# A change to a kernel

A Trainium2 kernel in Tile. Each change is traced through the code before it is run; then its result is given, and at the end why.

## The inputs

From the reference program:

~~~python
D_MODEL = 1024
BATCH = 1
SEQ = 256
DEPTH = 1
ATT_HEADS = 8
ATT_HEAD_DIM = 128
ATT_WIDTH = ATT_HEADS * ATT_HEAD_DIM
MOBA_BLOCK = 256
MOBA_TOPK = 3
Q_CHUNK = 128
ROPE_THETA = 500000.0
ROPE_DIM = ATT_HEAD_DIM // 4
GDN_HEADS = 8
GDN_KDIM = 128
GDN_VDIM = 128
GDN_KWIDTH = GDN_HEADS * GDN_KDIM
GDN_VWIDTH = GDN_HEADS * GDN_VDIM
CONV_WIDTH = 4
GDN_CHUNK = 64
EPS = 1e-6
NEG = -1e30
IN_SPLITS = [ATT_WIDTH, ATT_WIDTH, ATT_WIDTH, ATT_WIDTH,
             GDN_KWIDTH, GDN_KWIDTH, GDN_VWIDTH, GDN_VWIDTH,
             GDN_HEADS, GDN_HEADS,
             D_MODEL, D_MODEL]
IN_COLS = int(sum(IN_SPLITS))
IN_OFFSETS = [int(o) for o in np.cumsum(IN_SPLITS)[:-1]]
PLE_DIM = 256
MLA_HEADS = 8
MLA_NOPE_DIM = 64
MLA_ROPE_DIM = 32
MLA_V_DIM = 64
Q_LORA_RANK = 384
KV_LORA_RANK = 256
SB_HEADS = 8
SB_HEAD_DIM = 64
MLA_WIDTH = MLA_HEADS * MLA_V_DIM
SB_WIDTH = SB_HEADS * SB_HEAD_DIM
MIX_WIDTH = MLA_WIDTH + SB_WIDTH
ROPE_THETA_2 = 10000.0
Q_BLOCK = 128
def setup_inputs(seed=0):
    out = dict(first_inputs(seed))
    for name, value in second_inputs(seed + 1).items():
        if name != "x":
            out[name + "_2"] = value
    return out
def setup_inputs(seed=0):
    import zlib
    import numpy as np
    out = dict(_drawn_inputs(seed))
    spreads = {}
    factors = {'b_router_2': 2.797, 'b_gu_2': 8.0, 'b_dn_2': 8.0, 'g_ple_2': 22.497}
    for name, (base, spread) in spreads.items():
        noise = np.random.default_rng([zlib.crc32(name.encode()), seed]).standard_normal(out[name].shape)
        drawn = base * np.exp(spread * noise) if base else spread * noise
        out[name] = __import__('jax').numpy.asarray(drawn.astype(out[name].dtype))
    for name, factor in factors.items():
        out[name] = (out[name] * factor).astype(out[name].dtype)
    return out
~~~

## The kernel

This version passes the check below. Parts that the changes do not touch are left out, as marked.

~~~python
from contextlib import ExitStack
import concourse.bass as bass
import concourse.tile as tile
from concourse import mybir
from concourse._compat import with_exitstack
F32 = mybir.dt.float32
F32R = mybir.dt.float32r
I32 = mybir.dt.int32
U32 = mybir.dt.uint32
AF = mybir.ActivationFunctionType
ALU = mybir.AluOpType
AX = mybir.AxisListType
P = 128
S = 256
D = 1024
NEG = -1e30
EPS = 1e-6
LEVELS = (2, 4, 8, 16, 32, 64)
def _consts():
    import numpy as np
    r = np.arange(P)[:, None]
    c = np.arange(P)[None, :]
# ... lines 23 to 52 left out
_CARR, _COFF = _consts()
@with_exitstack
def tile_net(ctx: ExitStack, tc: tile.TileContext, a: dict, dbg=None):
    nc = tc.nc
    V, A, G, T, SY = nc.vector, nc.scalar, nc.gpsimd, nc.tensor, nc.sync
    dbg = dbg or {}
    cst = ctx.enter_context(tc.tile_pool(name="cst", bufs=1))
    st = ctx.enter_context(tc.tile_pool(name="st", bufs=1))
    sm = ctx.enter_context(tc.tile_pool(name="sm", bufs=4))
    hres = cst.tile([P, 2, D], F32, name="hres")
# ... lines 63 to 65 left out
    ctab = [cst.tile([P, cuts[i + 1] - cuts[i]], F32, name=f"C{i}") for i in range(2)]
    SY.dma_start(ctab[0], a["const"][:, :cuts[1]])
    def cc(k):
        o, n = _COFF[k]
        i = max(i for i in range(3) if cuts[i] <= o)
        return ctab[i][:, o - cuts[i]:o - cuts[i] + n]
    ident = cc("ident")
    RAW, HL = 3, 2
# ... lines 74 to 76 left out
    def slots():
        return sum(n_ for _, _, n_ in raws)
    def load(src, kc, n, pool=None, rows="(k p) n -> p k n"):
# ... lines 80 to 88 left out
        raw = pool.tile([P, 2048], F32, name=name, bufs=nb)
        SY.dma_start(raw[:, :kc * n].rearrange("p (k n) -> p k n", k=kc), src.rearrange(rows, p=P))
        return raw
    def piece(src, kc, n, raw=None, by=None):
        if raw is None:
            raw = load(src, kc, n)
        i = count[1] % sum(n_ for _, n_ in parts)
        count[1] += 1
        pool, nb = parts[0] if i < parts[0][1] else parts[1]
        hi = pool.tile([P, 2048], F32R, name="whi", bufs=nb)
        lo = pool.tile([P, 2048], F32R, name="wlo", bufs=nb)
        m = kc * n
        split(hi[:, :m], lo[:, :m], raw[:, :m], by)
        v = lambda t: t[:, :m].rearrange("p (k n) -> p k n", k=kc)
        return v(hi), v(lo)
    def rows_piece(W, i, pool=None):
        nh, k0 = i // 2, (i % 2) * 4
        return load(W[k0 * P:(k0 + 4) * P, nh * 512:(nh + 1) * 512], 4, 512, pool)
    def proj_rows(pp, w, W, xh, xl, evac, raw=(), wide=2, name="pm"):
        pcs = []
        for i in range(4):
# ... lines 110 to 113 left out
            else:
                pcs.append([])
                for q in range(2):
                    h_ = w.tile([P, 2, 512], F32R, name="w4")
                    l_ = w.tile([P, 2, 512], F32R, name="w4")
                    split(h_, l_, r_[:, q * 1024:(q + 1) * 1024].rearrange("p (k n) -> p k n", k=2))
                    pcs[-1] += [(h_[:, k], l_[:, k]) for k in range(2)]
        for t in range(2):
            ts = slice(t * P, (t + 1) * P)
            for nh in range(2):
                ps = pp.tile([P, 512], F32, name=name)
# ... lines 125 to 130 left out
    def proj_tok_g(pp, w, xh, xl, nk, n, evac, raw=None):
        ps = [pp.tile([P, 512], F32, name="pm") for _ in range(2)]
# ... lines 133 to 147 left out
    def proj_tok_first(pp, w, xh, xl, n, evac, between, raw=(None, None)):
        step = 2048 // n
        pcs = [piece(w[k0 * P:min(k0 + step, 8) * P], min(step, 8 - k0), n, raw[k0 // step]) for k0 in (0, step)]
        for t in range(2):
            ts = slice(t * P, (t + 1) * P)
            ps = pp.tile([P, 512], F32, name="pm")
# ... lines 154 to 161 left out
    def proj_T_g(pp, w, xh, xl, nk, evac, raw=None):
        ps = [pp.tile([P, 512], F32, name="pm") for _ in range(2)]
# ... lines 164 to 179 left out
    def drain(g):
        for _ in g:
            pass
    def proj_tok(*x):
        drain(proj_tok_g(*x))
    def proj_T(*x):
        drain(proj_T_g(*x))
# ... lines 187 to 206 left out
    class Pool:
        def __init__(self, pool, **bufs):
            self.pool, self.bufs = pool, bufs
        def tile(self, shape, dt, name):
            return self.pool.tile(shape, dt, name=name, bufs=self.bufs[name])
    class Pair:
        def __init__(self, w):
            self.t = [w.tile([P, 4, S], F32R, name="w4") for _ in range(2)]
        def __getitem__(self, key):
            _, c, sl = key if len(key) == 3 else (*key, slice(None))
            return self.t[c // 4][:, c % 4, sl]
        def part(self, c0, n, sl=slice(None)):
            assert c0 // 4 == (c0 + n - 1) // 4
            return self.t[c0 // 4][:, c0 % 4:c0 % 4 + n, sl]
    class Room:
        def __init__(self):
            t = st.tile([P, 2048], F32R, name="raw", bufs=RAW)
            self.t = t.rearrange("p (c s) -> p c s", c=8)
        def __getitem__(self, key):
            return self.t[key]
        def part(self, c0, n, sl=slice(None)):
            return self.t[:, c0:c0 + n, sl]
    class View:
        def __init__(self, pair, c0):
            self.p, self.c0 = pair, c0
        def __getitem__(self, key):
            return self.p[(key[0], key[1] + self.c0) + tuple(key[2:])]
    def rsqrt(ss, n, scale, eps, name):
        t = sm.tile([P, 16], F32, name="rs_t")
        r = sm.tile([P, 16], F32, name=name)
        V.tensor_scalar(t[:, :n], ss, scale, eps, ALU.mult, ALU.add)
        G.tensor_tensor(r[:, :n], t[:, :n], cc("nhalf")[:, :n], ALU.pow)
        return r
    def transpose(out, in_):
        k = in_.shape[0]
        T.transpose(out, in_, ident[:k, :k])
    def bc(ap, n):
        return ap[:, :, None].broadcast_to([ap.shape[0], ap.shape[1], n])
    def bm(ap, n):
        return ap[:, None, :].broadcast_to([ap.shape[0], n, ap.shape[1]])
    def split(hi, lo, src, by=None):
        A.copy(hi, src)
        (by or V).tensor_tensor(lo, src, hi.bitcast(F32), ALU.subtract)
    vT = cst.tile([P, 8 + P], F32, name="vT")
    voff = {"pre_norm_w": 0}
    v0 = cst.tile([8, P], F32, name="vrow0")
    SY.dma_start(v0, a["pre_norm_w"].rearrange("o (c p) -> (o c) p", p=P))
    SY.dma_start(hres[:, 1], xsrc[:, 1])
    def vec(n, i=0):
        return vT[:, voff[n] + i:voff[n] + i + 1]
    def vecs(n, i, k):
        return vT[:, voff[n] + i:voff[n] + i + k]
    def norm_T(wk, pm, x, gname, xh, xl, tiles=(0, 1)):
        us = {}
        for t in tiles:
            ss = sm.tile([P, 1], F32, name="n_ss")
            u = us[t] = wk.tile([P, D], F32, name="w4")
# ... lines 264 to 266 left out
        for t in tiles:
            for b in range(2):
                ps = pm.tile([P, 4, P], F32, name="pm")
                for j in range(4):
                    transpose(ps[:, j], us[t][:, (4 * b + j) * P:(4 * b + j + 1) * P])
                uT = wk.tile([P, 4, P], F32, name="w2")
# ... lines 273 to 275 left out
    def softmax_T(wk, pm, heads, qT, kT, scale, normalise, res):
        rsum = sm.tile([P, 2, 4], F32, name="sf_r")
        p1 = wk.tile([P, 4, 256], F32, name="w4")
        p0 = wk.tile([P, 4, 256], F32, name="w4")
        for t in range(2):
# ... lines 281 to 283 left out
            ssum = sm.tile([P, 4], F32, name="sf_s")
            mx = sm.tile([P, 4], F32, name="sf_m")
            for b in range(t + 1):
                ps = pm.tile([P, per, kn], F32, name="pm")
# ... lines 288 to 301 left out
        PT = []
        dst = [wk.tile([P, 4, P], F32, name="w2") for _ in range(3)]
        for i, (pr, k0) in enumerate(((p0, 0), (p1, 0), (p1, P))):
            ps = pm.tile([P, 4, P], F32, name="pm")
# ... lines 306 to 311 left out
    def rope(wk, dst, src, cos2, sin2, nh):
        t1 = wk.pool.tile([P, 8, 32], F32, name="rp1", bufs=2)[:, :nh]
        t2 = wk.pool.tile([P, 8, 32], F32, name="rp2", bufs=2)[:, :nh]
        V.tensor_tensor(t1, src, bm(cos2, nh), ALU.mult)
        V.tensor_tensor(t2[:, :, 0:16], src[:, :, 16:32], bm(sin2[:, 0:16], nh), ALU.mult)
        V.tensor_tensor(t2[:, :, 16:32], src[:, :, 0:16], bm(sin2[:, 16:32], nh), ALU.mult)
        V.tensor_tensor(dst, t1, t2, ALU.add)
    keep = Pool(ctx.enter_context(tc.tile_pool(name="keep", bufs=1)), w4=4)
    ORDER = "01kstvo"
    cp = ctx.enter_context(ExitStack())
    pp = cp.enter_context(tc.tile_pool(name="pp", bufs=4, space=bass.MemoryType.PSUM))
    with ExitStack() as c1:
        wk = c1.enter_context(tc.tile_pool(name="wk", bufs=1))
        pm = c1.enter_context(tc.tile_pool(name="ps", bufs=4, space=bass.MemoryType.PSUM))
        NB = {"w4": 18, "w2": 16, "w1": 4}
# ... lines 327 to 329 left out
        ps = pm.tile([P, P], F32, name="pm")
# ... lines 331 to 335 left out
        ctab.append(wk.tile([P, cuts[3] - cuts[2]], F32, name="C2"))
# ... lines 337 to 342 left out
        vr = wk.tile([P, P], F32, name="vrow1")
# ... lines 344 to 350 left out
        ps = pm.tile([P, P], F32, name="pm")
        transpose(ps[:, :at], vr[:at])
        V.tensor_copy(vT[:, 8:8 + at], ps[:, :at])
        gdnw = wk.tile([P, 1], F32, name="gdnw")
        V.tensor_scalar(gdnw, vec("gdn_norm_w"), 0.5, None, ALU.mult)
        cos2 = wk.tile([P, 2, 2, 16], F32, name="cos2")
        sin2 = wk.tile([P, 2, 2, 16], F32, name="sin2")
        c2f = cos2.rearrange("p t a b -> p t (a b)")
        s2f = sin2.rearrange("p t a b -> p t (a b)")
        def angles():
            posi = sm.tile([P, 2], I32, name="posi", bufs=1)
            SY.dma_start(posi, a["positions_2"].rearrange("o (t p) -> p (o t)", p=P))
            posf = sm.tile([P, 2], F32, name="posf", bufs=1)
            V.tensor_copy(posf, posi)
            ang = sm.tile([P, 2, 16], F32, name="ang", bufs=1)
            kk = sm.tile([P, 2, 16], F32, name="angk", bufs=1)
            V.tensor_tensor(ang, bc(posf, 16), bm(cc("inv2"), 2), ALU.mult)
            MAGIC = 12582912.0
            TWO_PI = 6.283185307179586
# ... lines 370 to 372 left out
            PI = 3.1415925
# ... lines 374 to 386 left out
        alog = wk.tile([P, 8], F32, name="alog")
        dtb = wk.tile([P, 8], F32, name="dtb")
        SY.dma_start(alog, a["a_log"].broadcast_to([P, 8]))
        SY.dma_start(dtb, a["dt_bias"].broadcast_to([P, 8]))
        bet = wk.tile([P, 2, 8], F32, name="bet")
        gg = wk.tile([P, 2, 8], F32, name="gg")
        expG = wk.tile([P, 2, 8], F32, name="expG")
        nexpG = wk.tile([P, 8], F32, name="nexpG")
        kdf = wk.tile([P, 8], F32, name="kdf")
        hbet = wk.tile([P, 2, 8], F32, name="hbet")
        def decays():
            hi, lo = piece(w_in[:, 8192:8208], 8, 16)
            ps = pp.tile([16, 256], F32, name="pm")
# ... lines 400 to 404 left out
            bt = w.tile([P, 256], F32, name="w1")
            A.copy(bt[:16], ps)
            yield 1.0
            ps = pm.tile([P, 2, 16], F32, name="pm")
# ... lines 409 to 414 left out
            ea = sm.tile([P, 8], F32, name="ea")
            A.activation(ea, alog, AF.Exp)
            sp = sm.tile([P, 2, 8], F32, name="sp")
# ... lines 418 to 423 left out
            ps = pm.tile([P, 4, 8], F32, name="pm")
# ... lines 425 to 427 left out
            Gc = sm.tile([P, 8], F32, name="Gc")
# ... lines 429 to 434 left out
        def conv_half(hh, res):
            for i in range(3):
                cv = w.tile([P, 4, S], F32, name="w4")
                def ev(b, ps, i=i, cv=cv):
                    xpad = wk.tile([P, 2, 260], F32, name="xpad", bufs=2)
# ... lines 440 to 449 left out
                    th = w.tile([P, 2, S], F32, name="w2")
# ... lines 451 to 459 left out
        def four(f):
            ps = pm.tile([P, 4, P], F32, name="pm")
            for j in range(4):
                f(j, ps[:, j])
            return ps
        def heads4(l, r):
            return four(lambda j, o: T.matmul(o, l(j), r(j), start=True, stop=True))
        def gdn_half(hh, cq, ck, cv):
            hs = slice(hh * 4, hh * 4 + 4)
            KQ = [w.tile([P, 4, 2, P], F32, name="w4") for _ in range(2)]
            KT = w.tile([P, 4, S], F32, name="w4")
            vb = w.tile([P, 2, 4, P], F32, name="w4")
            kdec = w.tile([P, 4, P], F32, name="w2")
            MT, QK, TT, Ts = [], [], [], []
            for t in range(2):
                ts = slice(t * P, (t + 1) * P)
                dm = w.tile([P, 4, P], F32, name="w2")
                gl = w.tile([P, 4, P], F32, name="w2")
# ... lines 478 to 484 left out
                for nm, src, sc in (("q", cq, P ** -0.5), ("k", ck, None)):
                    dst = tk[nm] = w.tile([P, 4, P], F32, name="w2")
                    ps = four(lambda j, o: transpose(o, src[:, j, ts]))
                    sq = w.tile([P, 4, P], F32, name="w2")
                    A.activation(sq, ps, AF.Square)
                    ss = sm.tile([P, 4], F32, name="l_ss")
# ... lines 491 to 496 left out
                kb = w.tile([P, 4, P], F32, name="w2")
# ... lines 498 to 507 left out
                mq = w.tile([P, 4, 2, P], F32, name="w4")
                for b in range(2):
                    ps = pm.tile([P, 2, 2, P], F32, name="pm")
# ... lines 511 to 516 left out
                tt = w.tile([P, 4, P], F32, name="w2")
# ... lines 518 to 521 left out
                tn = w.tile([P, 4, P], F32, name="w2")
# ... lines 523 to 526 left out
            for li, s in enumerate(LEVELS):
                ev = [Ts[t].rearrange("p h (b o s) -> p h b o s", o=2, s=s)[:, :, :, 0] for t in range(2)]
                ys, pss = [], []
                for t in range(2):
                    ps = pm.tile([P, 4, 64], F32, name="pm")
                    for j in range(4):
                        T.matmul(ps[:, j], MT[t][:, j], ev[t][:, j], start=True, stop=True)
                    y = w.tile([P, 4, 64], F32, name="w1")
# ... lines 535 to 537 left out
                if s == 64:
                    for t in range(2):
                        ps = pm.tile([P, 4, 64], F32, name="pm")
# ... lines 541 to 544 left out
                for t in range(2):
                    ps = pm.tile([P, 4, 64], F32, name="pm")
# ... lines 547 to 550 left out
                for t in range(2):
                    ps = four(lambda j, o: transpose(o, Ts[t][:, j]))
                    tt = w.tile([P, 4, P], F32, name="w2")
# ... lines 554 to 556 left out
            vn = [w.tile([P, 4, P], F32, name="w2") for _ in range(2)]
            st_ = w.tile([P, 4, P], F32, name="w2")
# ... lines 559 to 564 left out
            o = w.tile([P, 2, 4, P], F32, name="w4")
# ... lines 566 to 568 left out
            R = w.tile([P, 4, P], F32, name="w2")
# ... lines 570 to 581 left out
            oT = w.tile([P, 4, S], F32, name="w4")
            oTb[hh] = oT
            for t in range(2):
                sq = w.tile([P, 4, P], F32, name="w2")
                A.activation(sq, o[:, t], AF.Square)
                ss = sm.tile([P, 4], F32, name="l_ss")
# ... lines 588 to 595 left out
        def attn_proj(hh, tok):
            for i, nm in enumerate("qkv"):
                z = w.tile([P, 2, 4, P], F32, name="w4")
                def ev(t, ps, z=z, nm=nm):
                    p3 = ps.rearrange("p (h d) -> p h d", h=4)
                    A.copy(z[:, t], p3)
                    if nm != "v":
                        rope(w, z[:, t, :, 0:32], p3[:, :, 0:32], cc("cosa")[:, t * 32:t * 32 + 32],
                             cc("sina")[:, t * 32:t * 32 + 32], 4)
                base = i * 1024 + hh * 512
                yield from proj_tok_g(pp, w_in[:, base:base + 512], xh, xl, 8, 512, ev)
                tok[nm] = z
        def attn_half(hh, tok):
            qk = {}
            for nm in "qk":
                d = w.tile([P, 4, S], F32, name="w4")
# ... lines 612 to 618 left out
            PT, _ = res[0]
            oT = w.tile([P, 4, S], F32, name="w4")
# ... lines 621 to 625 left out
            ps = pm.tile([P, 4, P], F32, name="pm")
# ... lines 627 to 631 left out
        def z_half(base, hh, res):
            sz = w.tile([P, 4, S], F32, name="w4")
            def ev(b, ps):
                th = w.tile([P, 2, S], F32, name="w2")
                A.activation(th, ps, AF.Tanh, scale=0.5)
                V.scalar_tensor_tensor(sz[:, 2 * b:2 * b + 2], th, 1.0, ps, ALU.add, ALU.mult)
            yield from proj_T_g(pp, w_in[:, base + hh * 512:base + hh * 512 + 512], xh, xl, 8, ev)
            res.append(sz)
        def gate_half(br, hh, res):
            gt = w.tile([P, 4, S], F32, name="w4")
            def ev(b, ps):
                A.activation(gt[:, 2 * b:2 * b + 2], ps, AF.Tanh, scale=0.5)
            base = 8208 + br * 1024 + hh * 512
            yield from proj_T_g(pp, w_in[:, base:base + 512], xh, xl, 8, ev)
            res.append(gt)
# ... lines 647 to 669 left out
        mg = [w.tile([P, 4, S], F32, name="w4") for _ in range(2)]
# ... lines 671 to 676 left out
                def ev(b, ps, br=br, hh=hh):
                    g = gates[br * 2 + hh][:, 2 * b:2 * b + 2]
                    m = mg[hh][:, 2 * b:2 * b + 2]
                    if br == 0:
                        V.scalar_tensor_tensor(m, g, 1.0, ps, ALU.add, ALU.mult)
                    else:
                        V.scalar_tensor_tensor(g, g, 1.0, ps, ALU.add, ALU.mult)
                        V.tensor_tensor(m, m, g, ALU.add)
# ... lines 685 to 691 left out
        pnw = w.tile([P, D], F32, name="w4")
        SY.dma_start(pnw, a["post_norm_w"].broadcast_to([P, D]))
        oo = [w.tile([P, D], F32, name="w4") for _ in range(2)]
        ssq = sm.tile([P, 2, 2], F32, name="po_ss")
        def ev(t, nh, ps):
            o = oo[t][:, nh * 512:nh * 512 + 512]
            A.copy(o, ps)
            j = w.tile([P, 512], F32, name="w2")
# ... lines 700 to 702 left out
            s1 = sm.tile([P, 1], F32, name="po_s1")
# ... lines 704 to 716 left out
        cq = w.tile([P, 2, 384], F32, name="w4")
        ckv = w.tile([P, 2, 288], F32, name="w4")
        kr = sm.tile([P, 2, 1, 32], F32, name="kr", bufs=1)
        lh = Pair(w)
        ll = Pair(w)
        qtok = [w.tile([P, 8, 96], F32, name="w4") for _ in range(2)]
        ktok = [w.tile([P, 8, 96], F32, name="w4") for _ in range(2)]
        vm = w.tile([P, 2, 8, 64], F32, name="w4")
        om = w.tile([P, 2, 8, 64], F32, name="w4")
        osb = w.tile([P, 2, 8, 64], F32, name="w4")
        def latent(src, n, c0_, gname):
            for t in range(2):
# ... lines 729 to 732 left out
                sq = w.tile([P, 512], F32, name="w2")
                ss = sm.tile([P, 1], F32, name="n_ss")
# ... lines 735 to 739 left out
                ps = pm.tile([P, 4, P], F32, name="pm")
                for j in range(m):
                    transpose(ps[:, j], sq[:, j * P:(j + 1) * P])
                uT = w.tile([P, 4, P], F32, name="w2")
# ... lines 744 to 746 left out
        def lora(g):
            def ev(t, ps):
                p3 = ps.rearrange("p (h d) -> p h d", h=4)
                q3 = qtok[t][:, 4 * g:4 * g + 4]
                A.copy(q3[:, :, 0:64], p3[:, :, 0:64])
                rope(w, q3[:, :, 64:96], p3[:, :, 64:96], c2f[:, t], s2f[:, t], 4)
            yield from proj_tok_g(pp, a["w_uq_2"][0][:, g * 384:(g + 1) * 384], lh, ll, 3, 384, ev)
            def ev2(t, ps):
                p3 = ps.rearrange("p (h d) -> p h d", h=4)
                A.copy(ktok[t][:, 4 * g:4 * g + 4, 0:64], p3[:, :, 0:64])
                A.copy(vm[:, t, 4 * g:4 * g + 4], p3[:, :, 64:128])
            yield from proj_tok_g(pp, a["w_ukv_2"][0][:, g * 512:(g + 1) * 512], View(lh, 4), View(ll, 4), 2, 512, ev2)
        def mla(g):
            qT = w.tile([P, 4, S], F32, name="w4")
            kT = w.tile([P, 4, S], F32, name="w4")
            for src, dst in ((qtok, qT), (ktok, kT)):
                for t in range(2):
                    ps = pm.tile([P, 4, P], F32, name="pm")
# ... lines 765 to 771 left out
            for t in range(2):
                ps = pm.tile([P, 4, 64], F32, name="pm")
# ... lines 774 to 779 left out
        SC = 64 ** -0.5
        uneg = w.tile([P, P], F32, name="w1")
        def stick(g, qsT, ksT):
            sp0 = w.tile([P, 4, S], F32, name="w4")
            sp1 = w.tile([P, 4, P], F32, name="w2")
            ls0 = w.tile([P, 4, S], F32, name="w4")
            ls1 = w.tile([P, 4, P], F32, name="w2")
            zs = []
            for par in range(2):
                rs = slice(64 * par, 64 * par + 64)
                hs = slice(2 * par, 2 * par + 2)
                z0 = pm.tile([P, 2, S], F32, name="pm")
                z1 = pm.tile([P, 2, P], F32, name="pm")
# ... lines 793 to 798 left out
                for z, sp, ls in ((z0, sp0[:, hs], ls0[:, hs]), (z1, sp1[:, hs], ls1[:, hs])):
# ... lines 800 to 802 left out
                    zz = w.tile([P, 2, S], F32, name="w2")[:, :, :z.shape[2]]
# ... lines 804 to 812 left out
            for b in range(2):
                ps = pm.tile([P, 2, S], F32, name="pm")
# ... lines 815 to 819 left out
            ps = pm.tile([P, 4, P], F32, name="pm")
# ... lines 821 to 827 left out
            for t in range(2):
                ps = pm.tile([P, 4, 64], F32, name="pm")
# ... lines 830 to 838 left out
        def out_T(src, t, c0_, gname):
            ts = slice(t * P, (t + 1) * P)
            sf = src[:, t].rearrange("p h d -> p (h d)")
            sq = w.tile([P, 512], F32, name="w2")
            ss = sm.tile([P, 1], F32, name="n_ss")
# ... lines 844 to 846 left out
            ps = pm.tile([P, 4, P], F32, name="pm")
            for j in range(4):
                transpose(ps[:, j], sq[:, j * P:(j + 1) * P])
            uT = w.tile([P, 4, P], F32, name="w2")
# ... lines 851 to 853 left out
        def out_part(t, nh, hi, lo, c0_):
            ts = slice(t * P, (t + 1) * P)
            mh, ml = turned
            ps = acc[2 * t + nh]
            for k in range(4):
                T.matmul(ps, mh[:, c0_ + k, ts], hi[:, k], start=c0_ + k == 0, stop=False)
                T.matmul(ps, mh[:, c0_ + k, ts], lo[:, k], start=False, stop=False)
                T.matmul(ps, ml[:, c0_ + k, ts], hi[:, k], start=False, stop=c0_ + k == 7)
        def out_first():
            while len(ready) < 2:
                yield 0.0
            turned.extend(Pair(keep) for _ in range(2))
            for t in range(2):
                out_T(om, t, 0, "g_out_mla_2")
                yield 0.0
            pcs.extend(piece(None, 4, 512, w_) for w_ in wo[:2])
            acc.extend(pp.tile([P, 512], F32, name="pm") for _ in range(4))
            for t in range(2):
                out_part(t, 0, *pcs[0], 0)
                yield 0.0
        def fill2():
# ... lines 875 to 880 left out
            qsT = w.tile([P, 4, S], F32, name="w4")
            ksT = w.tile([P, 4, S], F32, name="w4")
            yield from proj_T_g(pp, w_in2[:, 672:1184], xh, xl, 8, lambda b, ps: A.activation(qsT[:, 2 * b:2 * b + 2], ps, AF.Copy, scale=SC))
            for c_ in ORDER:
# ... lines 885 to 892 left out
                elif c_ == "v":
                    v_ = w.tile([P, 2, 512], F32, name="w4")
# ... lines 895 to 912 left out
    raw2 = ctx.enter_context(tc.tile_pool(name="raw2", bufs=1))
    raws += [(raw2, "raw", RAW2), (raw2, "whi", 2), (raw2, "wlo", 2), (st, "whi", HL), (st, "wlo", HL)]
    parts.append((raw2, 2))
    NE = 32
    NJ = 15
    wgu = a["w_gu_2"].rearrange("o e d f -> (o e d) f")
    wdn = a["w_dn_2"].rearrange("o e d f -> (o e d) f")
    def pieces(units):
        for i in range(len(units) + 1):
            if i < len(units):
                rs = [p["row"]() for p in units[i]["places"]]
                for k in range(8):
                    for r in rs:
                        yield wgu[bass.ds(r + k * P, P)], 1, 2 * D, "(k p) n -> p k n"
            if i:
                rs = [p["row"]() for p in units[i - 1]["places"]]
                for q in range(4):
                    for r in rs:
                        yield wdn[bass.ds(r + q * 2 * P, 2 * P)], 2, D, "(p k) n -> p k n"
    def ahead_or_none(order):
        for src, kc, m, rows in order:
            return load(src, kc, m, None, rows), kc, m
    def ahead(order, n, pool=None):
        return [(load(src, kc, m, pool, rows), kc, m) for src, kc, m, rows in (next(order) for _ in range(n))]
    def in_register(ap):
        r = []
        def row():
            if not r:
                r.append(nc.values_load(ap, engines=[mybir.EngineType.SP], min_val=0, max_val=NE - 1) * D)
            return r[0]
        return row
    with ExitStack() as c3:
        kp = c3.enter_context(tc.tile_pool(name="kp", bufs=1))
        vm_ = kp.tile([P, 2, NE], F32, name="vm_")
        gate = kp.tile([P, 2, NE], F32, name="gate")
        sel = kp.tile([P, 2, NE], F32, name="sel")
        selp = kp.tile([P, 2, NE], F32, name="selp")
        ov = kp.tile([P, NE], F32, name="ov")
        st0 = kp.tile([P, NE], F32, name="st0")
        ce = kp.tile([P, NE], F32, name="ce")
        cnt = kp.tile([P, NE], F32, name="cnt")
        vo = kp.tile([P, 2], F32, name="vo")
        eidi = kp.tile([P, NE], I32, name="eidi")
        vp = kp.tile([P, 2, NE], F32, name="vp")
        gp = kp.tile([P, 2, NE], F32, name="gp")
        o0 = kp.tile([P, NE], F32, name="o0")
        novi = kp.tile([P, 1], I32, name="novi")
        bguT = kp.tile([P, NE, 16], F32, name="bguT")
        lgs = [kp.tile([P, NE], F32, name="lg", bufs=2) for _ in range(2)]
        m8 = [kp.tile([P, 8], F32, name="m8", bufs=2) for _ in range(2)]
# ... lines 963 to 965 left out
        DBL, NS = 15, 3
        def place(i):
            col = lambda x, y: lambda t: (x if i < NS else y)[:, t, i:i + 1]
            bias = lambda: bguT[:, i]
            v = [col(vm_, vp)] + [lambda t: vo[:, t:t + 1]] * (i == DBL)
            return dict(v=v, g=col(gate, gp), bias=lambda: bguT[:, i],
                        row=(lambda: i * D) if i < NS else in_register(eidi[0:1, i:i + 1]))
        def unit(ps_, i):
            return dict(places=ps_, at=i)
        def kind(b):
            return "pair" if len(b["places"]) == 2 else "double" if len(b["places"][0]["v"]) == 2 else "single"
        def rows_of(b):
            return [(v, p["g"]) for p in b["places"] for v in p["v"]]
        with ExitStack() as c4:
            wk = c4.enter_context(tc.tile_pool(name="wk3", bufs=1))
            pm = c4.enter_context(tc.tile_pool(name="pm3", bufs=4, space=bass.MemoryType.PSUM))
            gmo = wk.tile([P, D], F32, name="gmo")
            SY.dma_start(gmo, a["g_moe_2"].broadcast_to([P, D]))
            brt = wk.tile([P, NE], F32, name="brt")
            SY.dma_start(brt, a["b_router_2"].broadcast_to([P, NE]))
            wr = wk.tile([P, 8, NE], F32, name="wr")
            SY.dma_start(wr, a["w_router_2"][0].rearrange("(k p) e -> p k e", p=P))
            sums = wk.tile([P, 2, P], F32, name="sums")
            SY.dma_start(sums, a["const"][:, cuts[2]:cuts[2] + 2 * P].rearrange("p (a b) -> p a b", a=2))
            ones, ustr = sums[:, 0], sums[:, 1]
            brs = [wk.tile([P, 2 * P], F32, name="br", bufs=2) for _ in range(2)]
            for g in range(2):
                SY.dma_start(brs[g], a["b_gu_2"][0].rearrange("e (q f) -> (e q) f", f=2 * P)[g * P:(g + 1) * P])
            places = [place(i) for i in range(NE)]
            units = [unit(places[:1], 0)]
            for i in range(1, NE):
                if len(units[-1]["places"]) == 1 and len(units) > 1 and DBL not in (i, i - 1):
                    units[-1]["places"].append(places[i])
                else:
                    units.append(unit([places[i]], i))
            order = pieces(units)
            ready = ahead(order, RAW + RAW2 + 4)
            rr, ut = [], []
            us = [wk.tile([P, D], F32, name="u", bufs=2) for _ in range(2)]
            uTs = [wk.tile([P, 8, P], F32, name="uT", bufs=2) for _ in range(2)]
            ssq = sm.tile([P, 2, 2], F32, name="po_ss")
            def turn(t, b):
                hs = slice(b * 512, b * 512 + 512)
                V.tensor_tensor(us[t][:, hs], hres[:, t, hs], gmo[:, hs], ALU.mult)
                ps = pm.tile([P, 4, P], F32, name="pm")
# ... lines 1011 to 1013 left out
                sq = wk.tile([P, 512], F32, name="sq")
                A.activation(sq, hres[:, t, hs], AF.Square, accum_out=ssq[:, t, b:b + 1])
                if b:
                    s1 = sm.tile([P, 1], F32, name="po_s1")
                    V.tensor_tensor(s1, ssq[:, t, 0:1], ssq[:, t, 1:2], ALU.add)
                    rr.append(rsqrt(s1, 1, 1.0 / D, EPS, "n_r"))
            def choose(t):
                lg = lgs[t]
                ps = pm.tile([P, NE], F32, name="pm")
# ... lines 1023 to 1025 left out
                i8 = wk.tile([P, 8], U32, name="i8", bufs=2)
                f8 = wk.tile([P, 8], F32, name="f8", bufs=2)
# ... lines 1028 to 1033 left out
            for g in range(2):
                ps = pm.tile([P, 2, P], F32, name="pm")
# ... lines 1036 to 1054 left out
            ps = pm.tile([P, 3, NE], F32, name="pm")
# ... lines 1056 to 1063 left out
            for t in range(2):
                ut.append(keep.tile([P, D], F32, name="w4"))
                A.activation(ut[t], us[t], AF.Copy, scale=rr[t][:, :1])
        def gates():
            for t in range(2):
                nm = kp.tile([P, 1], F32, name="nm", bufs=2)
                lg = lgs[t]
                V.tensor_scalar(nm, m8[t][:, 0:1], -1.0, None, ALU.mult)
                A.activation(lg, lg, AF.Exp, bias=nm)
                V.tensor_tensor(lg, lg, sel[:, t], ALU.mult)
                sg = kp.tile([P, 1], F32, name="sg", bufs=2)
                V.tensor_reduce(sg, lg, AX.X, ALU.add)
                V.reciprocal(sg, sg)
                V.tensor_scalar(gate[:, t], lg, sg, None, ALU.mult)
            yield
        n0 = kp.tile([P, NE], F32, name="n0")
        def chosen():
            most, mi, mf = kp.tile([P, 8], F32, name="most"), kp.tile([P, 8], U32, name="mi"), kp.tile([P, 1], F32, name="mf")
            x = kp.tile([P, NE], F32, name="x")
# ... lines 1083 to 1094 left out
        def changes():
            V.tensor_scalar(n0, o0, -1.0, 1.0, ALU.mult, ALU.add)
            for src, dst, own in ((vm_, vp, vo), (gate, gp, None)):
                x2 = kp.tile([P, 2, NE], F32, name="x2")
                V.tensor_tensor(x2, src, bm(o0, 2), ALU.mult)
                e = kp.tile([P, 2], F32, name="e", bufs=2)
# ... lines 1101 to 1108 left out
            x3 = wk.tile([P, NE, 16], F32, name="sw", bufs=4)
            V.tensor_tensor(x3, bguT, bc(o0, 16), ALU.mult)
            e = kp.tile([P, 16], F32, name="e16")
            V.tensor_reduce(e, x3.rearrange("p e c -> p c e"), AX.X, ALU.add)
            V.tensor_tensor(x3, bc(o0, 16), bm(bguT[:, DBL], NE), ALU.mult)
            V.tensor_tensor(bguT, bguT, bc(n0, 16), ALU.mult)
            V.tensor_tensor(bguT, bguT, x3, ALU.add)
            V.tensor_copy(bguT[:, DBL], e)
            yield
        def overflow():
            V.tensor_scalar(ov, cnt, 64.0, None, ALU.is_gt)
            V.tensor_tensor(st0, ov, o0, ALU.mult)
            V.scalar_tensor_tensor(ov, cnt, 128.0, ov, ALU.is_gt, ALU.add)
            V.scalar_tensor_tensor(ov, cnt, 192.0, ov, ALU.is_gt, ALU.add)
            V.tensor_tensor(ov, ov, st0, ALU.subtract)
            cs = [ce, kp.tile([P, NE], F32, name="cs")]
            V.tensor_copy(cs[1], ov)
            for i in range(5):
                s_, d_ = cs[(i + 1) % 2], cs[i % 2]
                n = 1 << i
                V.tensor_copy(d_[:, :n], s_[:, :n])
                V.tensor_tensor(d_[:, n:], s_[:, n:], s_[:, :NE - n], ALU.add)
            yield
            V.tensor_copy(novi, ce[:, NE - 1:NE])
            V.tensor_tensor(st0, ce, ov, ALU.subtract)
            yield
        cp.close()
        wk = c3.enter_context(tc.tile_pool(name="wk4", bufs=1))
        ph = c3.enter_context(tc.tile_pool(name="ph", bufs=4, space=bass.MemoryType.PSUM))
        pm = c3.enter_context(tc.tile_pool(name="pm4", bufs=4, space=bass.MemoryType.PSUM))
        def mm(*x_, **y_):
            return tc.keep_in_program_order(T.matmul(*x_, **y_))
        def turn_(out, in_):
            k = in_.shape[0]
            return tc.keep_in_program_order(T.transpose(out, in_, ident[:k, :k]))
        def gather(b):
            vs = [v for v, _ in rows_of(b)]
            nb = len(vs)
            dd = wk.tile([P, 2, 2, 64], F32, name="dd", bufs=1)
            for t in range(2):
                for i in range(nb):
                    V.tensor_scalar(dd[:, t, i], iota, vs[i](t), None, ALU.is_equal)
            b["xs"] = wk.tile([P, 8, P], F32, name="xs", bufs=2)
            n = nb * 64
            yield
            for z in range(2):
                ps = pm.tile([P, 4, P], F32, name="pm")
                for c_ in range(4):
                    ds_ = slice((4 * z + c_) * P, (4 * z + c_ + 1) * P)
                    for t in range(2):
                        mm(ps[:, c_, :n], ut[t][:, ds_], dd[:, t, :nb], start=t == 0, stop=t == 1)
                A.copy(b["xs"][:, 4 * z:4 * z + 4, :n], ps[:, :, :n])
                yield
        def scatter_rows(b):
            dg = wk.tile([P, 2, 2, 64], F32, name="dg", bufs=1)
            rs = rows_of(b)
            for t in range(2):
                for i, (v, g) in enumerate(rs):
                    n = 3 - len(rs)
                    V.tensor_scalar(dg[:, t, i:i + n], bm(iota, n), v(t), g(t), ALU.is_equal, ALU.mult)
            yield
            ps = pm.tile([P, 2, P], F32, name="pm")
            for t in range(2):
                turn_(ps[:, t], dg[:, t].rearrange("p a s -> p (a s)"))
            b["oh"] = wk.tile([P, 2, P], F32R, name="ohT", bufs=3)
            b["gs"] = wk.tile([P, 1], F32, name="gs", bufs=3)
            V.tensor_scalar(b["oh"], ps, 0.0, None, ALU.is_gt)
            V.tensor_reduce(b["gs"], ps.rearrange("p t k -> p (t k)"), AX.X, ALU.add)
            yield
        def activation(b, z):
            kd = kind(b)
            n = 1 if kd == "single" else 2
            m = 8 // n
            if z < n:
                gl = []
                for i in range(2):
                    ps = pm.tile([P, m, 64 * n], F32, name="pm")
                    for c_ in range(m):
                        q, k = (z * m + c_) // 2, c_ % 2
                        h = b["hs"][i][:, q * 2 * P + k:(q + 1) * 2 * P:2]
                        if n == 1:
                            mm(ps[:, c_], h, cc("fold"), start=True, stop=True)
                        else:
                            turn_(ps[:, c_], h)
                    gl.append(ps)
                for i in range(2):
                    ps = gl[i]
                    g = gl[i] = wk.tile([P, m, 64 * n], F32, name="sw", bufs=4)
                    cs = slice(i * 8 + z * m, i * 8 + z * m + m)
                    if kd == "pair":
                        bi = bguT[:, b["at"]:b["at"] + 2, cs].rearrange("p e c -> p c e")
                        bi = bi[:, :, :, None].broadcast_to([P, m, 2, 64])
                        V.tensor_tensor(g.rearrange("p c (e s) -> p c e s", e=2), ps.rearrange("p c (e s) -> p c e s", e=2), bi, ALU.add)
                    else:
                        V.tensor_tensor(g, ps, bc(b["places"][0]["bias"]()[:, cs], 64 * n), ALU.add)
                    if i:
                        V.tensor_scalar(g, g, 7.0, -7.0, ALU.min, ALU.max)
                    else:
                        V.tensor_scalar(g, g, 7.0, None, ALU.min)
                        A.activation(g, g, AF.Silu, scale=1.702)
                g, l = gl
                V.scalar_tensor_tensor(g, l, 1.0, g, ALU.add, ALU.mult)
                act = wk.tile([P, m, 64 * n], F32, name="act", bufs=4)
                A.activation(act, g, AF.Copy, scale=1 / 1.702)
                b["act"].append(act)
                yield
        def gated(b, yp, room):
            b["y"] = yh, yl = [wk.tile([P, D], F32R, name=nm, bufs=nb) for nm, nb in (room or (("yh", 1), ("yl", 1)))]
            for n_ in range(2):
                ns = slice(n_ * 512, n_ * 512 + 512)
                A.activation(yh[:, ns], yp[n_], AF.Copy, scale=b["gs"])
                V.scalar_tensor_tensor(yl[:, ns], yp[n_], b["gs"], yh[:, ns].bitcast(F32), ALU.mult, ALU.subtract)
        def combine(b, tiles=(0, 1)):
            for t in tiles:
                pss = [pm.tile([P, 512], F32, name="pm") for _ in range(2)]
                for nh in range(2):
                    ns = slice(nh * 512, nh * 512 + 512)
                    for i, y in enumerate(b["y"]):
                        mm(pss[nh], b["oh"][:, t], y[:, ns], start=i == 0, stop=i == 1)
                for nh in range(2):
                    o = hres[:, t, nh * 512:nh * 512 + 512]
                    V.tensor_tensor(o, o, pss[nh], ALU.add)
                yield
        def bias_of(ev):
            br = wk.tile([P, 512], F32, name="sw", bufs=4)[:8, :2 * P]
            SY.dma_start(br, a["b_gu_2"][0].rearrange("e (q f) -> e q f", f=2 * P)[bass.ds(ev, 1)].rearrange("o q f -> (o q) f"))
            ps = pm.tile([P, 2, 8], F32, name="pm")
            for k in range(2):
                turn_(ps[:, k], br[:, k::2])
            bi = wk.tile([P, 16], F32, name="bie")
            V.tensor_copy(bi.rearrange("p (q k) -> p k q", k=2), ps)
            return bi
        def run(units, order, ready, more=None, room=None):
            more = more or {}
            n = len(units)
            held = []
            def refill():
                while len(ready) < slots() - 1 - len(held):
                    r = ahead_or_none(order)
                    if r is None:
                        return
                    ready.append(r)
            def nxt():
                if not ready:
                    ready.extend(ahead(order, 1))
                raw, kc, m = ready.pop(0)
                return raw[:, :kc * m].rearrange("p (k n) -> p k n", k=kc)
            def products(kd, outs, chunk, x, ws, z, nchunks, js=(0, 1)):
                for j in js:
                    o = outs[j]
                    sl = slice(j * 512, j * 512 + 512)
                    if kd == "double":
                        mm(o, x(None, chunk), ws[0][:, z, sl], start=chunk == 0, stop=chunk == nchunks - 1)
                        continue
                    for i in range(2):
                        if kd == "pair":
                            c_, w_, zz = chunk, ws[i], z
                            first, last = c_ == 0, c_ == nchunks - 1
                        else:
                            c_ = chunk + i
                            w_, zz = (ws[i], z) if len(ws) == 2 else (ws[0], z + i)
                            first, last = c_ < 2, c_ >= nchunks - 2
                        mm(o[64 * i:64 * i + 64], x(i, c_), w_[:, zz, sl], start=first, stop=last)
            todo = []
            def start(g):
                next(g, None)
                todo.append(g)
            def flush():
                for g in todo:
                    drain(g)
                todo.clear()
            def after(i):
                todo.extend(f(held) for f in more.get(i, ()))
            drain(gather(units[0]))
            after(-1)
            if n > 1:
                start(gather(units[1]))
            flush()
            done = []
            for i in range(n + 1):
                if i < n:
                    b = units[i]
                    kd = kind(b)
                    xs = b["xs"]
                    x = lambda h, c_: xs[:, c_] if h is None else xs[:, c_, 64 * h:64 * h + 64] if kd == "pair" else xs[:, c_, :64]
                    hp = [ph.tile([P, 512], F32, name="ph") for _ in range(4)]
                    k = 0
                    while k < 8:
                        ws = [nxt() for _ in range(1 if kd == "double" else 2)]
                        products(kd, hp, k, x, ws, 0, 8, range(4))
                        refill()
                        k += 2 if kd == "single" else 1
                    b["act"] = []
                    b["hs"] = [wk.tile([P, D], F32, name="hs", bufs=2) for _ in range(2)]
                    for j in (0, 2, 1, 3):
                        (V.tensor_copy if j // 2 else A.copy)(b["hs"][j // 2][:, j % 2 * 512:j % 2 * 512 + 512], hp[j])
                    if i + 2 < n:
                        start(gather(units[i + 2]))
                    sc = scatter_rows(b)
                    next(sc)
                    todo += [activation(b, 0), sc, activation(b, 1)]
                if i:
                    b = units[i - 1]
                    kd = kind(b)
                    act = b["act"]
                    m = 8 // len(act)
                    half = lambda t_, c_: t_[:, c_ % m]
                    x = lambda h, c_: (half(act[c_ // m], c_) if h is None else
                                       half(act[c_ // m], c_)[:, 64 * h:64 * h + 64] if kd == "pair" else half(act[c_ // m], c_))
                    yp = [pm.tile([P, 512], F32, name="pm") for _ in range(2)]
                    for q in range(4):
                        ws = [nxt() for _ in b["places"]]
                        for z in range(0, 2, 2 if kd == "single" else 1):
                            products(kd, yp, 2 * q + z, x, ws, z, 8)
                        refill()
                    gated(b, yp, room)
                    if i == n:
                        done.append(b)
                    else:
                        todo.append(combine(b))
                flush()
                after(i)
            flush()
            return done[0]
        def load_biases(held):
            bdn.extend(wk.tile([P, 512], F32, name="bdn", bufs=2) for _ in range(2))
            for nh in range(2):
                nc.gpsimd.dma_start(bdn[nh][:NE], a["b_dn_2"][0][:, nh * 512:nh * 512 + 512])
            yield
        def biases(held):
            gT = wk.tile([P, 2, P], F32, name="gT")
            ps = pm.tile([P, 2, P], F32, name="pm")
            for t in range(2):
# ... lines 1342 to 1344 left out
            for nh in range(2):
                for t in range(2):
                    ns = slice(nh * 512, nh * 512 + 512)
                    ps = pm.tile([P, 512], F32, name="pm")
# ... lines 1349 to 1352 left out
        def blocks(held):
            nov.append(nc.values_load(novi[0:1, 0:1], min_val=0, max_val=NJ))
            yield
        def further():
# ... lines 1357 to 1359 left out
            with tc.If(nov[0] > 0):
                with tc.For_i(0, nov[0]) as jv:
                    ji = wk.tile([P, 2], I32, name="ji")
                    cur = wk.tile([P, 2, 2], F32, name="cur")
                    oh = wk.tile([P, NE], F32, name="oh")
                    x1 = wk.tile([P, NE], F32, name="x1")
                    bs = wk.tile([P, 2], F32, name="bs")
                    jf = wk.tile([P, 1], F32, name="jf")
# ... lines 1368 to 1393 left out
        def load_embed(held):
            held.append(1)
            pt = wk.tile([P, 2, 256], F32, name="bdn", bufs=2)
            nc.gpsimd.dma_start(pt, a["p_2"][0, 0].rearrange("(t p) d -> p t d", p=P))
            emb.extend((load(a["w_ple_proj_2"][0], 2, D), pt))
            yield
        def embed(held):
            w_, pt = emb
            ps = pm.tile([P, 2, 2, P], F32, name="pm")
# ... lines 1403 to 1405 left out
            pT = wk.tile([P, 2, S], F32, name="sw", bufs=4)
# ... lines 1407 to 1409 left out
            pv.extend(keep.tile([P, D], F32, name="w4") for _ in range(2))
            for t in range(2):
                for nh in range(2):
                    ps = pm.tile([P, 512], F32, name="pm")
# ... lines 1414 to 1418 left out
        first = [lambda held, g=g: g() for g in (chosen, gates, changes, overflow)]
        last = run(units, order, ready, {-1: first, 2: [load_biases], 3: [biases], 4: [blocks], len(units) - 4: [load_embed], len(units) - 3: [embed]})
        if "h3" in dbg:
            SY.dma_start(dbg["h3"].rearrange("(t p) d -> p t d", p=P), hres)
# ... lines 1423 to 1428 left out
        gf = wk.tile([P, D], F32, name="xs", bufs=2)
# ... lines 1430 to 1432 left out
        ssq = sm.tile([P, 2, 2], F32, name="po_ss")
        rr = []
        def total(t):
            s1 = sm.tile([P, 1], F32, name="po_s1")
            V.tensor_tensor(s1, ssq[:, t, 0:1], ssq[:, t, 1:2], ALU.add)
            return rsqrt(s1, 1, 1.0 / D, EPS, "n_r")
        for t in range(2):
            ts = slice(t * P, (t + 1) * P)
            drain(combine(last, (t,)))
            for b in range(2):
                ps = pm.tile([P, 4, P], F32, name="pm")
                for j in range(4):
                    transpose(ps[:, j], hres[:, t, (4 * b + j) * P:(4 * b + j + 1) * P])
                uT = wk.tile([P, 4, P], F32, name="sw", bufs=4)
                V.tensor_tensor(uT, ps, bc(vecs("g_ple_2", 4 * b, 4), P), ALU.mult)
                split(xh.part(4 * b, 4, ts), xl.part(4 * b, 4, ts), uT)
            for b in range(2):
                sg = wk.tile([P, 512], F32, name="sw", bufs=4)
# ... lines 1451 to 1454 left out
        ssq = sm.tile([P, 2, 2], F32, name="po_ss")
        og = {}
        def ev(t, nh, ps):
            ns = slice(nh * 512, nh * 512 + 512)
            o = hres[:, t, ns]
            sg = wk.tile([P, 512], F32, name="sw", bufs=4)
# ... lines 1461 to 1464 left out
            og[nh] = wk.tile([P, D], F32, name="hs", bufs=2)[:, :512]
# ... lines 1466 to 1477 left out
_INS = ["x", "pre_norm_w", "w_in", "conv_w", "a_log", "dt_bias", "gdn_norm_w", "w_branch_a", "w_branch_b", "w_out",
# ... lines 1479 to 1481 left out
def kernel(**inputs):
# ... lines 1483 to 1487 left out
    for name in _INS + ["const"]:
        v = np.ascontiguousarray(_CARR if name == "const" else inputs[name])
        arrays[f"in_{name}_dram"] = v
        aps[name] = nc.dram_tensor(f"in_{name}_dram", v.shape, mybir.dt.from_np(v.dtype), kind="ExternalInput").ap()
    aps["out"] = nc.dram_tensor("out_0_dram", (1, S, D), F32, kind="ExternalOutput").ap()
# ... lines 1493 to 1497 left out
~~~

## The check

Each version is built for the chip and then run in the instruction-level simulator with its race detector on. The run must end, and the outputs must be finite and agree with the reference within bounds. A version can fail by a data race, a semaphore race, a deadlock, NaN or inf, wrong values, a read of memory that it has not written, or a refusal by the build. The simulator fills memory that was never written with NaN and refuses most reads of bytes that still belong to an earlier tile. Tile gives a tile its slot at its first write; tiles of one tag take their slots in the order in which the code first writes them, while other ready work may be reordered; a deadlock over slots is found when the kernel is built. The race detector takes semaphore waits and drains, with what follows from them, as order. Queue order serves between TensorE's matmuls and transposes, except in the row-tile case below; on another engine it does not order a compute instruction's write after an earlier compute instruction's read, whatever the distance. It also counts as data races, when nothing orders them, two engines on one PSUM bank and 32-partition quadrant, reads included; two matmuls from different row tiles of one tiling mode into one bank and quadrant; and two Pool instructions in which different Q7 cores both read or both write the same 16 partitions, the cores being counted from each operand's start partition. A wait on an engine's compute instruction covers its earlier compute instructions. Most reads of SBUF or PSUM bytes last written under another tensor's name are refused, padding included.

## Change 1, to the kernel above

~~~diff
--- before.py
+++ after.py
@@ -1281,9 +1281,6 @@
                 todo.extend(f(held) for f in more.get(i, ()))
             drain(gather(units[0]))
             after(-1)
-            if n > 1:
-                start(gather(units[1]))
-            flush()
             done = []
             for i in range(n + 1):
                 if i < n:
@@ -1302,8 +1299,8 @@
                     b["hs"] = [wk.tile([P, D], F32, name="hs", bufs=2) for _ in range(2)]
                     for j in (0, 2, 1, 3):
                         (V.tensor_copy if j // 2 else A.copy)(b["hs"][j // 2][:, j % 2 * 512:j % 2 * 512 + 512], hp[j])
-                    if i + 2 < n:
-                        start(gather(units[i + 2]))
+                    for u_ in units[i + 2:i + 3] if i else units[1:3]:
+                        start(gather(u_))
                     sc = scatter_rows(b)
                     next(sc)
                     todo += [activation(b, 0), sc, activation(b, 1)]
~~~

### Trace

1. Hunk one removes `if n > 1: start(gather(units[1]))` and the `flush()` after `after(-1)` in `run`. It touches the order of `chosen`, `gates`, `changes`, `overflow` and the first step of `gather(units[1])`.
Hunk two replaces `start(gather(units[i + 2]))` under `if i + 2 < n` by a loop over `units[i + 2:i + 3] if i else units[1:3]`. At i = 0 it starts two gathers, and later one. It touches tags `dd` (bufs=1), `xs` (bufs=2), PSUM tag `pm`, and through the value columns `vm_` and `vp`.

2. Slices first. At i = 0, `units[1:3]` gives units 1 and 2; at i = 1, `units[3:4]`; at a middle i, unit i+2; at i = n-2 and n-1 the slice is empty. Every unit above 0 is gathered once, so nothing is missing or repeated.

3. What did the removed flush execute? `after(-1)` does `todo.extend(f(held) for f in more.get(i, ()))`, and each lambda returns a generator object, none of whose body has run. The old `flush()` drained `chosen`, `gates`, `changes` and `overflow` before the loop. Now they sit in `todo` until the `flush()` near the end of trip i = 0. Anything that trip 0 emits before that point now precedes them in program order.

4. Does `dd` with one buffer lock up when two gathers start together? `next(gather(unit 1))` writes dd #1 and yields; `next(gather(unit 2))` then writes dd #2, which needs the slot of dd #1. That slot is freed by unit 1's `mm(ps[:, c_, :n], ut[t][:, ds_], dd[:, t, :nb], ...)`, emitted later in the flush. No printed TensorE instruction before those matmuls reads dd #2, and other ready work may be reordered past the blocked Vector write. The printed lines show no cycle; some lines of `chosen` and `changes` are left out. `xs` is first written in the order units 1, 2, and xs of unit 0 has had its last read by the `products` of trip 0. No proven deadlock.

5. Which columns does the gather of unit 2 read? `units` starts as unit 0 = place 0. At place 1, `len(units) > 1` is false, so unit 1 begins with place 1; place 2 joins it. Place 3 opens unit 2 and place 4 joins. `NS = 3`, so `col(vm_, vp)` gives `vm_` for places 0 to 2 and `vp` for places 3 and 4.
The first step of `gather(units[2])` is `V.tensor_scalar(dd[:, t, i], iota, vs[i](t), None, ALU.is_equal)` with `vp[:, t, 3:4]` and `vp[:, t, 4:5]`.

6. Who writes `vp`? Its printed producer is `changes`, through `for src, dst, own in ((vm_, vp, vo), (gate, gp, None))`; the body that fills `dst` is partly left out. `changes` needs `o0`, which belongs with `chosen`. Both are undrained at this point, so the Vector read comes before the write in program order. Dependencies follow program order, so the later write becomes one that waits for the read; it cannot feed it.

7. Does the rest of trip 0 share the fault? `sc = scatter_rows(b); next(sc)` runs next, before the flush. For unit 0 it executes `V.tensor_scalar(dg[:, t, i:i + n], bm(iota, n), v(t), g(t), ALU.is_equal, ALU.mult)`, where `g` is `col(gate, gp)` at i = 0, that is `gate[:, t, 0:1]`. The printed writer of that column is `V.tensor_scalar(gate[:, t], lg, sg, None, ALU.mult)` in `gates`, still waiting in `todo`. The old flush closed this read; no printed line closes it now.

8. Could an earlier fill exist? Lines 963 to 965 and parts of `choose` are left out. `gates` computes the gates from `lg`, `m8` and `sel`, and nothing printed earlier writes `gate` or `vp`. Their `kp` bytes are therefore unwritten, or last written under an earlier pool's name.

9. `gather(units[1])` reads only `vm_`, columns 1 and 2, which the old order already read before `changes`; `activation(b, 0)` follows the four generators in `todo`, so its `bguT` read keeps its place.

10. Weighing: the reads of `vp` by unit 2's gather and of `gate` by unit 0's scatter precede their only printed writers on every schedule, whereas a slot cycle over `dd` is only possible. The forecast is a refused read of memory that was never written or belongs to an earlier tile, met first at `vp` or `gate`.

Verdict before the run: it reads memory that it has not written, or goes out of bounds (chance of passing: 3 in 100).

### Result

The version read memory that it had not written, or went out of bounds.

~~~text
RuntimeError: Attempt to read data for sbuf tensor gate_5493 (id: 662) accessed memory that's potentially conflicting with
  - w4_4316 (line 211, id: 500)
~~~

## Trying a fix

Step 7 found it: the refused read of `gate_5493` is unit 0's `scatter_rows`, and its bytes still belong to `w4_4316`. Step 6's `vp` read shares the slip. The repair must drain `chosen`, `gates`, `changes` and `overflow` before both, yet keep them behind unit 0's products.

~~~diff
--- before.py
+++ after.py
@@ -1300,6 +1300,10 @@
                     for j in (0, 2, 1, 3):
                         (V.tensor_copy if j // 2 else A.copy)(b["hs"][j // 2][:, j % 2 * 512:j % 2 * 512 + 512], hp[j])
-                    for u_ in units[i + 2:i + 3] if i else units[1:3]:
-                        start(gather(u_))
+                    if i == 0:
+                        if n > 1:
+                            start(gather(units[1]))
+                        flush()
+                    if i + 2 < n:
+                        start(gather(units[i + 2]))
                     sc = scatter_rows(b)
                     next(sc)
~~~

The flush in trip 0 writes `gate`, `gp` and `vp` before unit 2's gather and unit 0's scatter read them, and `dd` of unit 1 is consumed before `dd` of unit 2. The new risk is an early `eidi` load through `refill`: places 3 and 4 are reached at piece 29, while trip 0 likely requests 18 + `RAW2` at most, so only `RAW2` of 11 or more would reach it. Left-out lines of `chosen` remain a small risk. Chance of passing: 90 in 100.

The patched version passed the check.

The pass confirms the order of `gates` and `changes` before their readers; it was not run on a chip. It is a cure that keeps unit 0's products first and gives up starting units 1 and 2 together. Not all four "must drain": `overflow` writes `ov`, `st0`, `ce`, `cs` and `novi`, which neither reader uses, so its place is extra order. Neither reader uses `gp` either: unit 0's scatter reads `gate`, and unit 2's gather reads `vp`. The bound 18 + `RAW2` guessed at left-out lines.

## Why change 1 failed

The rule that decides is that most reads of bytes last written under another tensor's name are refused, this Vector read of `gate` included. It comes from the check. Before the change, the `flush()` behind `after(-1)` protected both reads; a write that comes later in program order can only wait for the read.

On a chip, unit 0's scatter and unit 2's row selection would be computed from stale bytes (not run).

The trace in hindsight. Step 7 decided it, and step 3 supplied the reason. The result settles step 10's choice between `vp` and `gate`: the refusal named `gate`. It also settles step 4's doubt, since the version reached a data read with one `dd` buffer, so the build found no slot cycle. Steps 6 and 8 leaned on partly left-out bodies of `changes` and `choose`; the message bears out step 8 for `gate`, while no run shows the `vp` read failing by itself. The patched version has neither early read.

To carry over. When a change removes or moves a flush of queued generators, list each body it used to run and the tiles that body writes, then check every read now emitted before the next flush.
